# A change to a kernel

A Trainium2 kernel in raw Bass. Each change is traced through the code before it is run; then its result is given, and at the end why.

## The inputs

From the reference program:

~~~python
D_MODEL = 1024
BATCH = 1
SEQ = 512
DEPTH = 1
LRU_WIDTH = 512
LRU_BLOCKS = 8
LRU_BLOCK_DIM = LRU_WIDTH // LRU_BLOCKS
LRU_CONV = 4
LRU_C = 8.0
N_HEADS = 8
HEAD_DIM = 64
ATT_WIDTH = N_HEADS * HEAD_DIM
MIX_WIDTH = LRU_WIDTH + ATT_WIDTH
IN_WIDTH = 2 * LRU_WIDTH + 3 * ATT_WIDTH
MOBA_BLOCK = 256
MOBA_TOPK = 3
Q_CHUNK = 32
D_FF = 3072
FFN_CONV = 3
PLE_DIM = 256
EPS = 1e-6
NEG = -1e30
kernel_name = "hymba_rglru_moba_convffn_ple"
_drawn_inputs = setup_inputs
def setup_inputs(seed: int = 0) -> dict:
    key = jax.random.key(seed)
    ks = jax.random.split(key, 24)
    f32 = jnp.float32
    def nrm(k, shape, scale):
        return jax.random.normal(k, shape, f32) * scale
    def gain(k, shape):
        return 1.0 + 0.05 * jax.random.normal(k, shape, f32)
    u = jax.random.uniform(ks[9], (DEPTH, LRU_WIDTH), f32, 0.9, 0.999)
    a0 = u ** (1.0 / LRU_C)
    lru_lambda = jnp.log(a0) - jnp.log1p(-a0)
    return {
        "x": nrm(ks[0], (BATCH, SEQ, D_MODEL), 1.0),
        "p": nrm(ks[1], (DEPTH, BATCH, SEQ, PLE_DIM), 1.0),
        "ln_mix": gain(ks[2], (DEPTH, D_MODEL)),
        "w_in": nrm(ks[3], (DEPTH, D_MODEL, IN_WIDTH), D_MODEL ** -0.5),
        "conv_w": nrm(ks[4], (DEPTH, LRU_CONV, LRU_WIDTH), LRU_CONV ** -0.5),
        "conv_b": nrm(ks[5], (DEPTH, LRU_WIDTH), 0.01),
        "gate_a_w": nrm(ks[6], (DEPTH, LRU_BLOCKS, LRU_BLOCK_DIM, LRU_BLOCK_DIM), LRU_BLOCK_DIM ** -0.5),
        "gate_a_b": nrm(ks[7], (DEPTH, LRU_WIDTH), 0.01),
        "gate_x_w": nrm(ks[8], (DEPTH, LRU_BLOCKS, LRU_BLOCK_DIM, LRU_BLOCK_DIM), LRU_BLOCK_DIM ** -0.5),
        "gate_x_b": nrm(ks[10], (DEPTH, LRU_WIDTH), 0.01),
        "lru_lambda": lru_lambda,
        "q_gain": gain(ks[11], (DEPTH, HEAD_DIM)),
        "k_gain": gain(ks[12], (DEPTH, HEAD_DIM)),
        "w_out": nrm(ks[13], (DEPTH, MIX_WIDTH, D_MODEL), MIX_WIDTH ** -0.5),
        "ln_ffn": gain(ks[14], (DEPTH, D_MODEL)),
        "w_up": nrm(ks[15], (DEPTH, D_MODEL, 2 * D_FF), D_MODEL ** -0.5),
        "ffn_conv_w": nrm(ks[16], (DEPTH, FFN_CONV, D_FF), FFN_CONV ** -0.5),
        "ffn_conv_b": nrm(ks[17], (DEPTH, D_FF), 0.01),
        "w_down": nrm(ks[18], (DEPTH, D_FF, D_MODEL), D_FF ** -0.5),
        "ln_ple": gain(ks[19], (DEPTH, D_MODEL)),
        "w_ple_gate": nrm(ks[20], (DEPTH, D_MODEL, D_MODEL), D_MODEL ** -0.5),
        "w_ple_proj": nrm(ks[21], (DEPTH, PLE_DIM, D_MODEL), PLE_DIM ** -0.5),
    }
def setup_inputs(seed=0):
    import zlib
    import numpy as np
    out = dict(_drawn_inputs(seed))
    spreads = {}
    factors = {'gate_a_b': 64.0,
     'gate_x_b': 60.922,
     'q_gain': 6.474,
     'k_gain': 7.162,
     'ffn_conv_b': 8.0,
     'ln_ple': 7.356,
     'conv_b': 2.798}
    for name, (base, spread) in spreads.items():
        noise = np.random.default_rng([zlib.crc32(name.encode()), seed]).standard_normal(out[name].shape)
        drawn = base * np.exp(spread * noise) if base else spread * noise
        out[name] = __import__('jax').numpy.asarray(drawn.astype(out[name].dtype))
    for name, factor in factors.items():
        out[name] = (out[name] * factor).astype(out[name].dtype)
    return out
~~~

## The kernel

This version passes the check below. Parts that the changes do not touch are left out, as marked.

~~~python
from contextlib import ExitStack
import concourse.bass as bass
from concourse import mybir
F32 = mybir.dt.float32
F32R = mybir.dt.float32r
I32 = mybir.dt.int32
ALU = mybir.AluOpType
ACT = mybir.ActivationFunctionType
AX = mybir.AxisListType
P = 128
T = 512
TT = T // P
D = 1024
KD = D // P
LRU = 512
LT = LRU // P
HEADS = 8
DH = 64
PAIRS = HEADS // 2
FF = 3072
FT = FF // P
PLE = 256
EPS = 1e-6
NEG = -1e30
RING = 4
CW = 1024
KB = 1024
C_XL = 0
C_GL = C_XL + LT
C_Q = C_GL + LT
C_K = C_Q + 4
C_V = C_K + 4
C_OL = C_V + 4
C_OA = C_OL + 4
C_UP = C_OA + 4
C_DN = C_UP + 2 * FT
C_PP = C_DN + 3 * KD
C_PG = C_PP + 2
N_CHUNKS = C_PG + 8
V_LN_MIX, V_CONV_W, V_CONV_B, V_BA, V_BX, V_LAM = 0, 8, 24, 28, 32, 36
V_LN_FFN, V_LN_PLE, V_QG, V_KG, NA = 40, 48, 56, 57, 58
V_FCW, V_FCB, NB = 58, 58 + 3 * FT, 4 * FT
NV = NA + NB
SCORES = ([((0, 3, 4, 0), (1, 3, 5, 0)), ((0, 1, 6, 0),)],
          [((0, 2, 4, 0), (1, 2, 5, 0)), ((0, 0, 4, 384), (1, 0, 5, 384)), ((1, 1, 6, 0),)])
STEPS = 2 * PAIRS
V_ORDER = (3, 0, 1, 2)
TURNED = [(0, 0, 512, (0,)), (512, 1, 512, (1, 3)), (1024, 2, 256, (2,))]
PV_BANK = 7
TEND = 0
FILL_BANK = [3, 7, 3, 3, 3, 3, 3, 3]
OA_BANK = [3, 4, 5, 6, 0, 1, 2, 7]
S_OFF = {3: 0, 2: 512, 0: 896, 1: 1024}
PT_OFF = {0: 0, 1: 512, 3: 896, 2: 1024}
S_COLS = 1280
def slope(h):
    return 2.0 ** (-8.0 * (h + 1) / HEADS)
def build(nc, x, x_t, p_t, lead_in, weights, vectors, gates, out):
    with ExitStack() as ctx:
        arena = 203 * KB
        base = [nc.sbuf_base + 31 & ~31]
        def at(name, shape, offset, dt=F32):
            return nc.alloc_sbuf_tensor_at(name, shape, dt, offset=base[0] + offset)
        def sem(name):
            return ctx.enter_context(nc.semaphore(name))
# ... lines 66 to 69 left out
        uhi = at("uhi", [P, KD, T], 64 * KB, F32R)
        ulo = at("ulo", [P, KD, T], 80 * KB, F32R)
        BIG = 96 * KB
# ... lines 73 to 85 left out
        qkThi = [at("qThi", [P, PAIRS, T], BIG + 76 * KB, F32R), at("kThi", [P, PAIRS, T], BIG + 84 * KB, F32R)]
        qkTlo = [at("qTlo", [P, PAIRS, T], 207 * KB, F32R), at("kTlo", [P, PAIRS, T], BIG, F32R)]
# ... lines 88 to 97 left out
        TMP = 192 * KB
# ... lines 99 to 112 left out
        lead = at("lead", [P, KD + 2 * P], TMP + 6 * KB)
        junk = [at("junk0", [P, D], TMP + 2 * KB), at("junk1", [P, D], 207 * KB)]
        ptok = at("ptok", [P, 2, T], 207 * KB)
        pThi = at("pThi", [P, 2, T], 211 * KB, F32R)
        pTlo = at("pTlo", [P, 2, T], 215 * KB, F32R)
        ss1, rstd1 = (small[:, 4 * i:4 * i + 4] for i in range(2))
        z4, az4, e4, w4, s4, q4, h4 = (small[:, 16 + 4 * i:20 + 4 * i] for i in range(7))
        lam4 = vec[:, V_LAM:V_LAM + LT]
        spe4 = at("spe4", [P, LT], C0 + 2304)
        hb8 = at("hb8", [P, 2 * LT], C0 + 2336)
        assert C0 + 2400 + 160 <= 207 * KB and base[0] + 219 * KB <= nc.sbuf_usable_end
        def parts(st):
            return [part for group in SCORES[st % 2] for part in group]
        def parts_upto(st):
            return sum(len(parts(i)) for i in range(st))
        bank = [ctx.enter_context(nc.psum_tensor(f"bank{i}", [P, 512], F32)) for i in range(8)]
        mbank = [bank[i] for i in (3, 4, 0, 1, 2, 5, 6, 7)]
        slab_in = [sem(f"slab_in{k}") for k in range(KD)]
        raw_in = [sem(f"raw_in{s}") for s in range(RING)]
        w_hi, w_lo = sem("w_hi"), sem("w_lo")
        chunk_done = sem("chunk_done")
        x_in = [sem(f"x_in{j}") for j in range(TT)]
        vec_in, gw_in, p_in = sem("vec_in"), sem("gw_in"), sem("p_in")
        half_in = [sem(f"half_in{k}") for k in range(KD + 1)]
        half_hi, half_lo, xl_done = sem("half_hi"), sem("half_lo"), sem("xl_done")
        ident_ok, dist_ok, pool_step = sem("ident_ok"), sem("dist_ok"), sem("pool_step")
        sp_step, sp_ok = sem("sp_step"), sem("sp_ok")
        exp_lam, exp_ok_lru, row_sq = sem("exp_lam"), sem("exp_ok_lru"), sem("row_sq")
        u_hi, u_lo = sem("u_hi"), sem("u_lo")
        ss_step, ms_ok, std_ok, rstd_ok = sem("ss_step"), sem("ms_ok"), sem("std_ok"), sem("rstd_ok")
        diag_ok, bc_done, rbc_ok = sem("diag_ok"), sem("bc_done"), sem("rbc_ok")
        lx_ok = sem("lx_ok")
        xs_ok, tap_ok, conv_step, gs_ok, gelu_ok = (sem(n) for n in ("xs_ok", "tap_ok", "conv_step", "gs_ok", "gelu_ok"))
        gw_hi, gw_lo, xc_hi, xc_lo = sem("gw_hi"), sem("gw_lo"), sem("xc_hi"), sem("xc_lo")
        gates_done, r_ok, i_ok, tanh_ok, sqrt_ok = (sem(n) for n in ("gates_done", "r_ok", "i_ok", "tanh_ok", "sqrt_ok"))
        den_ok, lru_step, y_ok, y_hi, y_lo = (sem(n) for n in ("den_ok", "lru_step", "y_ok", "y_hi", "y_lo"))
        sq_ok, red_ok, qk_step, qk_ms, qk_std, qk_norm_ok = (
            sem(n) for n in ("sq_ok", "red_ok", "qk_step", "qk_ms", "qk_std", "qk_norm_ok"))
        qk_t, qkT_hi, qkT_lo = sem("qk_t"), sem("qkT_hi"), sem("qkT_lo")
        v_hi, v_lo, qg_ok = sem("v_hi"), sem("v_lo"), sem("qg_ok")
        s_done, logit_ok, exp_ok, rinv_ok, prob_ok, top_ok = (
            sem(n) for n in ("s_done", "logit_ok", "exp_ok", "rinv_ok", "prob_ok", "top_ok"))
        pt_done, prT_hi, prT_lo, pv_done = (sem(n) for n in ("pt_done", "prT_hi", "prT_lo", "pv_done"))
        pv_moved, att_ok, att_hi, att_lo = (sem(n) for n in ("pv_moved", "att_ok", "att_hi", "att_lo"))
        half_done = sem("half_done")
        part_ok = sem("part_ok")
        res_add = sem("res_add")
        sqr, acc_ok, sos_done = sem("sqr"), sem("acc_ok"), sem("sos_done")
        g_out, f_tap, f_conv, f_gelu, v_out, f_prod, act_hi, act_lo = (
            sem(n) for n in ("g_out", "f_tap", "f_conv", "f_gelu", "v_out", "f_prod", "act_hi", "act_lo"))
        p_hi, p_lo, pp_done, pp_ok = (sem(n) for n in ("p_hi", "p_lo", "pp_done", "pp_ok"))
        last_done = sem("last_done")
# ... lines 165 to 167 left out
        def _(sp):
            def load(c, s):
                if isinstance(c, int) and c < 2 * RING:
                    sp.wait_ge(half_lo, 2 * (c - RING) + 3)
                else:
                    sp.wait_ge(w_lo, c - (2 * RING - 1))
                sp.dma_start(raw[s][:, :], weights[bass.ds(c * P, P), :]).then_inc(raw_in[s], 16)
            def load_slab(k):
                sp.dma_start(res[:, k, :], x_t[:, k, :]).then_inc(slab_in[k], 16)
            def load_x(j):
                sp.dma_start(xtok[:, j, :], x[j * P:(j + 1) * P, :]).then_inc(x_in[j], 16)
            def load_half(k):
                half_cols = slice((k % 2) * LRU, (k % 2 + 1) * LRU)
                sp.dma_start(raw[k // 2][:, half_cols], weights[(k // 2) * P:(k // 2 + 1) * P, half_cols]).then_inc(half_in[k], 16)
# ... lines 182 to 219 left out
            for half in range(2):
                c = slice(half * (T // 2), (half + 1) * (T // 2))
                sp.wait_ge(fin_ok, KD + half)
                sp.dma_start(out[:, KD - 1, c], fin[:, KD - 1, c]).then_inc(out_done, 16)
            sp.wait_ge(out_done, 16 * (KD + 1))
        @block.gpsimd
        def _(pool):
            nc.gpsimd.memset(ident[:, :], 0.0).then_inc(pool_step, 1)
            pool.wait_ge(pool_step, 1)
            nc.gpsimd.affine_select(out=ident[:, :], in_=ident[:, :], compare_op=ALU.not_equal, fill=1.0, base=0,
                                    pattern=[[-1, P]], channel_multiplier=1).then_inc(ident_ok, 1)
            nc.gpsimd.memset(ones[:, :], 1.0).then_inc(ident_ok, 1)
            nc.gpsimd.iota(iota[:, :], pattern=[[1, T]], base=-(T - P), channel_multiplier=-1).then_inc(pool_step, 1)
            pool.wait_ge(pool_step, 2)
            nc.gpsimd.tensor_copy(dist[:, :], iota[:, :]).then_inc(pool_step, 1)
            pool.wait_ge(pool_step, 3)
            nc.gpsimd.affine_select(out=dist[:, :], in_=dist[:, :], compare_op=ALU.is_ge, fill=NEG, base=T - P,
                                    pattern=[[-1, T]], channel_multiplier=1).then_inc(dist_ok, 1)
            def lo_part(c, s):
                pool.wait_ge(w_hi, c - (RING - 1))
                nc.gpsimd.tensor_tensor(wlo[s][:, 0:CW // 2], raw[s][:, 0:CW // 2], whi[s][:, 0:CW // 2].bitcast(F32), ALU.subtract)
                nc.gpsimd.tensor_tensor(wlo[s][:, CW // 2:CW], raw[s][:, CW // 2:CW], whi[s][:, CW // 2:CW].bitcast(F32),
                                        ALU.subtract).then_inc(w_lo, 1)
            for n in range(KD + 1):
                k = max(n - 1, 0)
                w = slice(n * 2 * P, (n + 1) * 2 * P) if n < 2 else slice((k % 2) * LRU, (k % 2 + 1) * LRU)
                pool.wait_ge(half_hi, n + 1)
                nc.gpsimd.tensor_tensor(wlo[k // 2][:, w], raw[k // 2][:, w] if n else lead[:, KD:KD + 2 * P],
                                        whi[k // 2][:, w].bitcast(F32), ALU.subtract).then_inc(half_lo, 1)
            for c in range(RING, 2 * RING):
                lo_part(c, c % RING)
            pool.wait_ge(gw_hi, 1)
            nc.gpsimd.tensor_tensor(gwlo[:, :, :, :], gw[:, :, :, :], gwhi[:, :, :, :].bitcast(F32), ALU.subtract).then_inc(gw_lo, 1)
            with pool.Fori(2, C_OA // RING) as i:
                for s in range(RING):
                    lo_part(s + i * RING, s)
            def att_split(pair):
                pool.wait_ge(att_ok, 2 * pair + 2)
                pool.wait_ge(att_hi, pair + 1)
                nc.gpsimd.tensor_tensor(mixlo[:, LT + pair, :], tmp[:, 3, :], mixhi[:, LT + pair, :].bitcast(F32),
                                        ALU.subtract).then_inc(att_lo, 1)
            def both_parts(c, s):
                pool.wait_ge(raw_in[s], 16 * (c // RING))
                pool.wait_ge(chunk_done, c - (RING - 1))
                nc.gpsimd.tensor_copy(whi[s][:, :], raw[s][:, :]).then_inc(w_hi, 1)
                lo_part(c, s)
            both_parts(C_OA, 0)
            both_parts(C_OA + 1, 1)
            att_split(0)
            both_parts(C_OA + 2, 2)
            att_split(1)
            both_parts(C_OA + 3, 3)
            att_split(2)
            with pool.Fori(C_UP // RING, N_CHUNKS // RING) as i:
                for s in range(RING):
                    lo_part(s + i * RING, s)
            for c in range(N_CHUNKS // RING * RING, N_CHUNKS):
                lo_part(c, c % RING)
        @block.scalar
        def _(act):
            act.dma_start(lead[:, :], lead_in[:, :]).then_inc(half_in[0], 16)
            def hi_part(c, s, use_done=True):
                act.wait_ge(raw_in[s], (c - s) * (16 // RING) if not isinstance(c, int) else 16 * (c // RING))
                if use_done:
                    act.wait_ge(chunk_done, c - (RING - 1))
                nc.scalar.activation(whi[s][:, :], raw[s][:, :], ACT.Copy).then_inc(w_hi, 1)
            def square_x(j):
                act.wait_ge(x_in[j], 16)
                if j:
                    act.wait_ge(row_sq, j - 1)
                nc.scalar.activation(junk[0][:, :], xtok[:, j, :], ACT.Square, accum_out=ss1[:, j:j + 1]).then_inc(row_sq, 1)
            def norm_x(c):
                act.wait_ge(slab_in[c], 16)
                nc.scalar.activation(uhi[:, c, :], res[:, c, :], ACT.Copy,
                                     scale=lead[:, c:c + 1]).then_inc(u_hi, 1)
            def hi_half(k):
                h = slice((k % 2) * LRU, (k % 2 + 1) * LRU)
                act.wait_ge(half_in[k], 16)
                nc.scalar.activation(whi[k // 2][:, h], raw[k // 2][:, h], ACT.Copy).then_inc(half_hi, 1)
# ... lines 299 to 303 left out
            for k in range(1, KD):
                norm_x(k)
                hi_half(k)
                if k == 4:
                    act.wait_ge(sp_step, 1)
                    nc.scalar.activation(e4, az4, ACT.Exp, scale=-1.0).then_inc(exp_lam, 1)
                    square_x(0)
            square_x(2)
# ... lines 312 to 320 left out
            def tap(m):
                act.wait_ge(xs_ok, m + 1)
                nc.scalar.activation(bank[m][:, :], lq[:, m, :], ACT.Identity,
                                     bias=vec[:, V_CONV_B + m:V_CONV_B + m + 1],
                                     scale=vec[:, V_CONV_W + 3 * LT + m:V_CONV_W + 3 * LT + m + 1]).then_inc(tap_ok, 1)
            def keep_conv(m):
                act.wait_ge(conv_step, 3 * (m + 1))
                if m < 2:
                    nc.scalar.activation(xchi[:, m, :], bank[m][:, :], ACT.Copy).then_inc(xc_hi, 1)
                nc.scalar.activation(lx[:, m, :], bank[m][:, :], ACT.Copy).then_inc(lx_ok, 1)
            def hi_conv(m):
                act.wait_ge(lx_ok, m + 1)
                act.wait_ge(gates_done, m - 1)
                nc.scalar.activation(xchi[:, m % 2, :], lx[:, m, :], ACT.Copy).then_inc(xc_hi, 1)
# ... lines 335 to 353 left out
            for m in range(LT):
# ... lines 355 to 361 left out
                act.wait_ge(conv_step, 3 * (m + 1))
                nc.scalar.activation(lq[:, m, :], lt[:, m, :], ACT.Exp, bias=spe4[:, m:m + 1], scale=spe4[:, m:m + 1]).then_inc(exp_ok_lru, 1)
                act.wait_ge(exp_ok_lru, m + 1)
                nc.scalar.activation(lt[:, m, :], lt[:, m, :], ACT.Tanh, bias=sp4[:, m:m + 1], scale=sp4[:, m:m + 1]).then_inc(tanh_ok, 1)
                hi_part(12 + m, m)
            def qk_squares(w):
                act.wait_ge(rstd_ok, 1)
                act.wait_ge(chunk_done, C_Q + 4 * (w + 1))
                for j in range(TT):
                    if w:
                        act.wait_ge(red_ok, j + 1)
                    nc.scalar.activation(tmp[:, j, :], bank[4 * w + j][:, :], ACT.Square, scale=rstd1[:, j:j + 1]).then_inc(sq_ok, 1)
            def qk_sqrt(w):
                act.wait_ge(qk_ms, w + 1)
                nc.scalar.activation(ssq[:, w, :], ssq[:, w, :], ACT.Sqrt).then_inc(qk_std, 1)
            def qk_turned(w):
                if w == 0:
                    act.wait_ge(qg_ok, HEADS)
                for r in range(PAIRS):
                    act.wait_ge(qk_t, PAIRS * w + r + 1)
                    gain = qg4[:, r:r + 1] if w == 0 else vec[:, V_KG:V_KG + 1]
                    nc.scalar.activation(qkThi[w][:, r, :], bank[4 * w + r][:, :], ACT.Copy, scale=gain).then_inc(qkT_hi, 1)
            qk_squares(0)
            for m in range(LT):
                act.wait_ge(den_ok, m + 1)
                nc.scalar.activation(lt[:, m, :], lt[:, m, :], ACT.Sqrt, scale=0.25).then_inc(sqrt_ok, 1)
            qk_sqrt(0)
            hi_part(16, 0)
            hi_part(17, 1)
            qk_turned(0)
            hi_part(18, 2)
            hi_part(19, 3)
            qk_squares(1)
            qk_sqrt(1)
            for m in range(LT):
                act.wait_ge(y_ok, m + 1)
                nc.scalar.activation(mixhi[:, m, :], lq[:, m, :], ACT.Copy).then_inc(y_hi, 1)
            hi_part(20, 0)
            hi_part(21, 1)
            qk_turned(1)
            hi_part(22, 2)
            hi_part(23, 3)
            def exps(st):
                for n, (e, i, _, _) in enumerate(parts(st)):
                    v = prob[(2 * (st // 2) + e) % 4][:, S_OFF[i]:S_OFF[i] + (i + 1) * P]
                    act.wait_ge(logit_ok, parts_upto(st) + n + 1)
                    nc.scalar.activation(v, v, ACT.Exp, bias=sm[:, st % 2, n:n + 1], scale=-1.0,
                                         accum_out=sm[:, st % 2, 10 + n:11 + n]).then_inc(exp_ok, 1)
            def top_scale(st):
                act.wait_ge(rinv_ok, st + 1)
                for n, (e, i, _, _) in enumerate(parts(st)):
                    if i >= TT - 2:
                        v = prob[(2 * (st // 2) + e) % 4][:, S_OFF[i]:S_OFF[i] + (i + 1) * P]
                        nc.scalar.activation(v, v, ACT.Copy, scale=sm[:, st % 2, 15 + n:16 + n]).then_inc(top_ok, 1)
            act.wait_ge(chunk_done, C_V + 4)
            for j in V_ORDER:
                nc.scalar.activation(vs[:, j, :, 0:DH], bank[j][:, :].rearrange("p (h d) -> p h d", d=DH), ACT.Copy,
                                     scale=rstd1[:, j:j + 1]).then_inc(v_hi, 1)
            def move_values(h):
                act.wait_ge(pv_done, h + 1)
                if h:
                    act.wait_ge(att_ok, h)
                to, of = DH * (h % 2), DH * (1 - h % 2)
                nc.scalar.activation(tmp[to:to + DH, 2, :], bank[PV_BANK][of:of + DH, :], ACT.Copy).then_inc(pv_moved, 1)
            def hi_att(pair):
                act.wait_ge(att_ok, 2 * pair + 2)
                nc.scalar.activation(mixhi[:, LT + pair, :], tmp[:, 3, :], ACT.Copy).then_inc(att_hi, 1)
            exps(0)
            top_scale(0)
            exps(1)
            top_scale(1)
            for h in range(HEADS):
                for part, (c0, b, w, _) in enumerate(TURNED):
                    act.wait_ge(pt_done, 3 * h + part + 1)
                    if h >= 2 and part == 0:
                        act.wait_ge(pv_done, h - 1)
                    nc.scalar.activation(prThi[h % 2][:, c0:c0 + w], bank[b][:, 0:w], ACT.Copy).then_inc(prT_hi, 1)
                if h:
                    move_values(h - 1)
# ... lines 441 to 448 left out
            def norm_hi(m):
                act.wait_ge(res_add, m + 1)
                nc.scalar.activation(uhi[:, m, :], res[:, m, :], ACT.Copy,
                                     scale=vec[:, m + V_LN_FFN:m + V_LN_FFN + 1]).then_inc(u_hi, 1)
            def square(m):
                if m >= 4:
                    act.wait_ge(acc_ok, m - 3)
                nc.scalar.activation(tmp[:, m % 4, :], res[:, m, :], ACT.Square).then_inc(sqr, 1)
# ... lines 457 to 501 left out
            def keep_pp(n):
                for t in range(TT):
                    if t < TT - 1:
                        act.wait_ge(pp_done, 3 * n + t + 1)
                    else:
                        act.wait_ge(chunk_done, C_PP + n + 1)
                    nc.scalar.activation(pp[:, 4 * n + t, :], mbank[4 * n + t][:, :], ACT.Copy).then_inc(pp_ok, 1)
            def sigmoid(n, m, c):
                act.wait_ge(gate_ok, n + 1)
                nc.scalar.activation(sg[:, m, c], sg[:, m, c], ACT.Sigmoid).then_inc(sig_ok, 1)
# ... lines 512 to 524 left out
        def _(dve):
            V = nc.vector
            def split_u(m, n, gain):
                dve.wait_ge(u_hi, n + 1)
                V.scalar_tensor_tensor(ulo[:, m, :], res[:, m, :],
                                       lead[:, m:m + 1] if gain == V_LN_MIX else vec[:, m + gain:m + gain + 1], uhi[:, m, :].bitcast(F32),
                                       ALU.mult, ALU.subtract).then_inc(u_lo, 1)
# ... lines 532 to 542 left out
            def step(ins):
                ins.then_inc(sp_step, 1)
                steps[0] += 1
                dve.wait_ge(sp_step, steps[0])
# ... lines 547 to 572 left out
            def conv(m):
                dve.wait_ge(tap_ok, m + 1)
                for k in range(1, 4):
                    w = V_CONV_W + (3 - k) * LT + m
                    V.scalar_tensor_tensor(bank[m][:, k:T], lq[:, m, 0:T - k], vec[:, w:w + 1], bank[m][:, k:T],
                                           ALU.mult, ALU.add).then_inc(conv_step, 1)
                    dve.wait_ge(conv_step, 3 * m + k)
            def scale_x(m):
                if m < LT - 1:
                    dve.wait_ge(xl_done, m + 1)
                else:
                    dve.wait_ge(chunk_done, LT)
                V.tensor_tensor(lq[:, m, :], bank[m][:, :], rbc[:, :], ALU.mult).then_inc(xs_ok, 1)
            def lo_conv(m):
                dve.wait_ge(xc_hi, m + 1)
                if m < 2:
                    dve.wait_ge(lx_ok, m + 1)
                V.tensor_tensor(xclo[:, m % 2, :], bank[m][:, :] if m < 2 else lx[:, m, :], xchi[:, m % 2, :].bitcast(F32),
                                ALU.subtract).then_inc(xc_lo, 1)
            def scale_g(m):
                dve.wait_ge(chunk_done, C_GL + m + 1)
                V.tensor_tensor(lg[:, m, :], bank[4 + m][:, :], rbc[:, :], ALU.mult).then_inc(gs_ok, 1)
# ... lines 595 to 610 left out
            def lru_next(ins):
                ins.then_inc(lru_step, 1)
                n_step[0] += 1
                dve.wait_ge(lru_step, n_step[0])
            def den(m):
                dve.wait_ge(i_ok, m + 1)
                dve.wait_ge(lx_ok, m + 1)
                lru_next(V.scalar_tensor_tensor(li[:, m, :], li[:, m, :], 1.0, lx[:, m, :], ALU.add, ALU.mult))
                dve.wait_ge(tanh_ok, m + 1)
                V.scalar_tensor_tensor(lx[:, m, :], lq[:, m, :], 1.0, lt[:, m, :], ALU.add, ALU.mult).then_inc(den_ok, 1)
                dve.wait_ge(den_ok, m + 1)
                lru_next(V.tensor_scalar(lx[:, m, :], lx[:, m, :], -1.0, 1.0, ALU.mult, ALU.add))
            def scan(m):
                dve.wait_ge(sqrt_ok, m + 1)
                lru_next(V.scalar_tensor_tensor(lt[:, m, :], lq[:, m, :], 1.0, lt[:, m, :], ALU.add, ALU.mult))
                lru_next(V.memset(lt[:, m, 0:1], 0.5))
                lru_next(V.tensor_tensor(li[:, m, :], li[:, m, :], lt[:, m, :], ALU.mult))
                lru_next(V.tensor_tensor_scan(lt[:, m, :], lx[:, m, :], li[:, m, :], 0.0, ALU.mult, ALU.add))
                dve.wait_ge(gelu_ok, m + 1)
                V.tensor_tensor(lq[:, m, :], lt[:, m, :], lg[:, m, :], ALU.mult).then_inc(y_ok, 1)
            def y_split(m):
                dve.wait_ge(y_hi, m + 1)
                V.tensor_tensor(mixlo[:, m, :], lq[:, m, :], mixhi[:, m, :].bitcast(F32), ALU.subtract).then_inc(y_lo, 1)
            def qk_sums(w):
                for j in range(TT):
                    dve.wait_ge(sq_ok, TT * w + j + 1)
                    V.tensor_reduce(ssq[:, w, j * HEADS:(j + 1) * HEADS], tmp[:, j, :].rearrange("p (h d) -> p h d", d=DH),
                                    AX.X, ALU.add).then_inc(red_ok, 1)
                dve.wait_ge(red_ok, TT * (w + 1))
                V.tensor_scalar(ssq[:, w, :], ssq[:, w, :], 1.0 / DH, EPS, ALU.mult, ALU.add).then_inc(qk_ms, 1)
            def qk_scale(w):
                dve.wait_ge(qk_std, w + 1)
                V.reciprocal(ssq[:, w, :], ssq[:, w, :]).then_inc(qk_step, 1)
                dve.wait_ge(qk_step, 2 * w + 1)
                v = ssq[:, w, :].rearrange("p (j h) -> p j h", h=HEADS)
                V.tensor_tensor(v, v, rstd1.unsqueeze(2).to_broadcast([P, TT, HEADS]), ALU.mult).then_inc(qk_step, 1)
                dve.wait_ge(qk_step, 2 * w + 2)
                for j in range(TT):
                    r = ssq[:, w, j * HEADS:(j + 1) * HEADS].unsqueeze(2).to_broadcast([P, HEADS, DH])
                    V.tensor_tensor(qk_tok[w][:, j, :].rearrange("p (h d) -> p h d", d=DH),
                                    bank[4 * w + j][:, :].rearrange("p (h d) -> p h d", d=DH), r, ALU.mult).then_inc(qk_norm_ok, 1)
            def qk_split(w):
                for r in range(PAIRS):
                    dve.wait_ge(qkT_hi, PAIRS * w + r + 1)
                    gain = qg4[:, r:r + 1] if w == 0 else vec[:, V_KG:V_KG + 1]
                    V.scalar_tensor_tensor(qkTlo[w][:, r, :], bank[4 * w + r][:, :], gain,
                                           qkThi[w][:, r, :].bitcast(F32), ALU.mult, ALU.subtract).then_inc(qkT_lo, 1)
# ... lines 658 to 678 left out
            def logits(st):
                if st == 0:
                    dve.wait_ge(dist_ok, 1)
                    dve.wait_ge(qk_norm_ok, 2 * TT)
                    dve.wait_ge(qk_t, 2 * PAIRS)
                p = st // 2
                dve.wait_ge(s_done, st + 1)
                if p >= 2:
                    dve.wait_ge(pt_done, 3 * (2 * p - 2))
                for n, (e, i, b, c0) in enumerate(parts(st)):
                    w = (i + 1) * P
                    V.tensor_tensor_reduce(prob[(2 * p + e) % 4][:, S_OFF[i]:S_OFF[i] + w], bank[b][:, c0:c0 + w],
                                           dist[:, (TT - 1 - i) * P:T], -slope(2 * p + e), -3.0 * NEG, ALU.add, ALU.min,
                                           sm[:, st % 2, n:n + 1]).then_inc(logit_ok, 1)
            def normalise(st):
                dve.wait_ge(exp_ok, parts_upto(st + 1))
                k = len(parts(st))
                V.reciprocal(sm[:, st % 2, 15:15 + k], sm[:, st % 2, 10:10 + k]).then_inc(rinv_ok, 1)
                dve.wait_ge(rinv_ok, st + 1)
                for n, (e, i, _, _) in enumerate(parts(st)):
                    if i >= TT - 2:
                        continue
                    v = prob[(2 * (st // 2) + e) % 4][:, S_OFF[i]:S_OFF[i] + (i + 1) * P]
                    V.tensor_scalar(v, v, sm[:, st % 2, 15 + n:16 + n], None, ALU.mult).then_inc(prob_ok, 1)
            def add_lru(m):
                if m % 2:
                    dve.wait_ge(chunk_done, C_OL + m // 2 + 1)
                else:
                    dve.wait_ge(half_done, m // 2 + 1)
                V.tensor_tensor(res[:, m, :], res[:, m, :], bank[FILL_BANK[m]][:, :], ALU.add).then_inc(part_ok, 1)
            def v_split(n):
                j = V_ORDER[n]
                dve.wait_ge(v_hi, n + 1)
                V.scalar_tensor_tensor(vs[:, j, :, DH:2 * DH], bank[j][:, :].rearrange("p (h d) -> p h d", d=DH), rstd1[:, j:j + 1],
                                       vs[:, j, :, 0:DH].bitcast(F32), ALU.mult, ALU.subtract).then_inc(v_lo, 1)
            v_split(0)
            logits(0)
            for n in range(1, TT):
                v_split(n)
            add_lru(0)
            normalise(0)
            logits(1)
            add_lru(1)
            normalise(1)
            def att_split(pair):
                dve.wait_ge(att_ok, 2 * pair + 2)
                dve.wait_ge(att_hi, pair + 1)
                V.tensor_tensor(mixlo[:, LT + pair, :], tmp[:, 3, :], mixhi[:, LT + pair, :].bitcast(F32),
                                ALU.subtract).then_inc(att_lo, 1)
            def add_values(h):
                dve.wait_ge(pv_moved, h + 1)
                if h % 2 == 0 and h:
                    dve.wait_ge(att_lo, h // 2)
                r = slice(DH * (h % 2), DH * (h % 2 + 1))
                V.tensor_tensor(tmp[r, 3, :], bank[PV_BANK][r, :], tmp[r, 2, :], ALU.add).then_inc(att_ok, 1)
            for h in range(HEADS):
# ... lines 735 to 738 left out
                for part, (c0, b, w, _) in enumerate(TURNED):
                    dve.wait_ge(prT_hi, 3 * h + part + 1)
                    V.tensor_tensor(prTlo[h % 2][:, c0:c0 + w], bank[b][:, 0:w], prThi[h % 2][:, c0:c0 + w].bitcast(F32),
                                    ALU.subtract).then_inc(prT_lo, 1)
# ... lines 743 to 748 left out
            def add_square(m):
                dve.wait_ge(sqr, m + 1)
                if m == 0:
                    V.tensor_copy(acc[:, :], tmp[:, 0, :]).then_inc(acc_ok, 1)
                else:
                    dve.wait_ge(acc_ok, m)
                    V.tensor_tensor(acc[:, :], acc[:, :], tmp[:, m % 4, :], ALU.add).then_inc(acc_ok, 1)
            dve.wait_ge(part_ok, KD)
            for s in range(4):
                dve.wait_ge(chunk_done, C_OA + s + 1)
                for m in (2 * s, 2 * s + 1):
                    V.tensor_tensor(res[:, m, :], res[:, m, :], bank[OA_BANK[m]][:, :], ALU.add).then_inc(res_add, 1)
# ... lines 761 to 795 left out
            def down(i, m):
                dve.wait_ge(chunk_done, i * 12 + (C_DN + 3 * m + 3))
                V.tensor_tensor(res[:, i * 4 + m, :], res[:, i * 4 + m, :], mbank[4 + m][:, :], ALU.add).then_inc(res_add, 1)
                dve.wait_ge(u_hi, i * 4 + (2 * KD + m + 1))
                V.scalar_tensor_tensor(ulo[:, i * 4 + m, :], res[:, i * 4 + m, :], vec[:, bass.ds(i * 4 + (V_LN_PLE + m), 1)],
                                       uhi[:, i * 4 + m, :].bitcast(F32), ALU.mult, ALU.subtract).then_inc(u_lo, 1)
                dve.wait_ge(sqr, i * 4 + (KD + m + 1))
                dve.wait_ge(acc_ok, i * 4 + (KD + m))
                V.tensor_tensor(acc[:, :], acc[:, :], tmp[:, 2 + m % 2, :], ALU.add).then_inc(acc_ok, 1)
# ... lines 805 to 818 left out
            def finish(n, m, c, source):
                V.tensor_tensor(sg[:, m, c], source, rbc[:, c], ALU.mult).then_inc(gate_ok, 1)
                dve.wait_ge(pp_ok, m + 1)
                dve.wait_ge(sig_ok, n + 1)
                V.tensor_tensor(sg[:, m, c], sg[:, m, c], pp[:, m, c], ALU.mult).then_inc(mul_ok, 1)
                dve.wait_ge(mul_ok, n + 1)
                V.tensor_tensor(fin[:, m, c], sg[:, m, c], res[:, m, c], ALU.add).then_inc(fin_ok, 1)
# ... lines 826 to 832 left out
        def _(pe):
            mm = nc.tensor.matmul
            def three(o, ahi, alo, bhi, blo, start, stop):
                mm(o, ahi, bhi, start=start, stop=False)
                mm(o, ahi, blo, start=False, stop=False)
                return mm(o, alo, bhi, start=False, stop=stop)
            def channels(c, s, o, vhi, vlo, k0, n_k, start, stop, w0=0, done=True, before=None):
                pe.wait_ge(w_lo, c - (RING - 1))
                for k in range(n_k):
                    if before:
                        before(k)
                    w = slice((w0 + k) * P, (w0 + k + 1) * P)
                    last = three(o, whi[s][:, w], wlo[s][:, w], vhi[:, k0 + k, :], vlo[:, k0 + k, :],
                                 start and k == 0, stop and k == n_k - 1)
                if done:
                    last.then_inc(chunk_done, 1)
            def tokens(c, s, o, vhi, vlo, k0, start, stop, rows=None):
                pe.wait_ge(w_lo, c - (RING - 1))
                for j in range(TT):
                    for k in range(2):
                        t, w = slice(j * P, (j + 1) * P), slice(k * T, (k + 1) * T)
                        last = three(o[j][:, :], vhi[:, k0 + k, t], vlo[:, k0 + k, t], whi[s][:, w], wlo[s][:, w],
                                     start and k == 0, stop and k == 1)
                    if j == TT - 1:
                        last.then_inc(chunk_done, 1)
                    elif rows:
                        last.then_inc(rows, 1)
# ... lines 860 to 878 left out
            def x_lru_last(m):
                for k in (KD - 2, KD - 1):
                    if m == 0:
                        pe.wait_ge(u_lo, k + 1)
                        pe.wait_ge(half_lo, k + 2)
                    w = slice((k % 2) * LRU + m * P, (k % 2) * LRU + (m + 1) * P)
                    last = three(bank[m][:, :], whi[3][:, w], wlo[3][:, w], uhi[:, k, :], ulo[:, k, :], False, k == KD - 1)
                last.then_inc(xl_done if m < LT - 1 else chunk_done, 1)
            def row_scale():
                pe.wait_ge(ident_ok, 2)
                pe.wait_ge(diag_ok, TT)
                mm(bank[7][:, :], ones[:, :], tmp[:, 3, :], start=True, stop=True).then_inc(bc_done, 1)
            pe.wait_ge(ident_ok, 1)
            for n in range(14):
# ... lines 893 to 895 left out
            for m in range(LT):
                x_lru_last(m)
            before = {0: lambda k: row_scale() if k == 4 else None, 3: lambda k: pe.wait_ge(rbc_ok, 1) if k == 0 else None}
            for m in range(LT):
                channels(C_GL + m, m, bank[4 + m][:, :], uhi, ulo, 0, KD, True, True, before=before.get(m))
            pe.wait_ge(gw_lo, 1)
            for s in range(4):
# ... lines 903 to 906 left out
                for g in range(2):
                    last = three(bank[4 + 2 * (s % 2) + g][:, :], gwhi[:, g, s, :], gwlo[:, g, s, :],
                                 xchi[:, s % 2, :], xclo[:, s % 2, :], True, True)
                last.then_inc(gates_done, 1)
                if s == 0:
                    pe.wait_ge(lx_ok, LT)
                    pe.wait_ge(xc_lo, 2)
                tokens(C_Q + s, s, bank[0:4], uhi, ulo, 2 * s, s == 0, s == 3)
            def turn(w):
                pe.wait_ge(qk_norm_ok, TT * (w + 1))
                for r in range(PAIRS):
                    for j in range(TT):
                        last = nc.tensor.transpose(bank[4 * w + r][:, j * P:(j + 1) * P],
                                                   qk_tok[w][:, j, r * P:(r + 1) * P], ident[:, :])
                    last.then_inc(qk_t, 1)
            pe.wait_ge(i_ok, LT)
            for s in range(4):
                tokens(C_K + s, s, bank[4:8], uhi, ulo, 2 * s, s == 0, s == 3)
                if s == 2:
                    turn(0)
            pe.wait_ge(qkT_lo, PAIRS)
            for s in range(4):
                tokens(C_V + s, s, bank[0:4], uhi, ulo, 2 * s, s == 0, s == 3)
                if s == 2:
                    turn(1)
            def scores(st):
                p = st // 2
                if st:
                    pe.wait_ge(logit_ok, parts_upto(st))
                    pe.wait_ge(qkT_lo, PAIRS + p + 1)
                for group in SCORES[st % 2]:
                    for term in range(3):
                        for e, i, b, c0 in group:
                            if st == 0 and term == 0:
                                pe.wait_ge(qkT_lo, PAIRS + b - 3)
                            r, w = slice(DH * e, DH * (e + 1)), (i + 1) * P
                            q = (qkThi, qkTlo, qkThi)[term][0][r, p, i * P:w]
                            k = (qkThi, qkThi, qkTlo)[term][1][r, p, 0:w]
                            last = mm(bank[b][:, c0:c0 + w], q, k, start=term == 0, stop=term == 2)
                last.then_inc(s_done, 1)
            def turn_probs(h):
                pe.wait_ge(prob_ok, 4 * (h // 2 + 1))
                pe.wait_ge(top_ok, 4 * (h // 2 + 1))
                if h:
                    pe.wait_ge(prT_lo, 3 * h)
                for c0, b, _, key_tiles in TURNED:
                    for kt in key_tiles:
                        for i in range(kt, TT):
                            src = prob[h % 4][:, S_OFF[i] + kt * P:S_OFF[i] + (kt + 1) * P]
                            at_ = PT_OFF[kt] - c0 + (i - kt) * P
                            last = nc.tensor.transpose(bank[b][:, at_:at_ + P], src, ident[:, :])
                    last.then_inc(pt_done, 1)
            def values(h):
                pe.wait_ge(prT_lo, 3 * (h + 1))
                if h:
                    pe.wait_ge(att_ok, h)
                else:
                    pe.wait_ge(part_ok, 2)
                for kt in range(TT):
                    w = T - kt * P
                    v = vs[:, kt, h, :]
                    for n, src in enumerate((prThi[h % 2], prTlo[h % 2])):
                        last = mm(bank[PV_BANK][:, kt * P:T], v, src[:, PT_OFF[kt]:PT_OFF[kt] + w],
                                  start=kt == 0 and n == 0, stop=kt == TT - 1 and n == 1)
                last.then_inc(pv_done, 1)
            def out_lru(h):
                c, s = C_OL + h // 2, h // 2
                pe.wait_ge(w_lo, c - (RING - 1))
                pe.wait_ge(y_lo, LT)
                pe.wait_ge(v_lo, 1)
                if h == 1:
                    pe.wait_ge(qkT_lo, 2 * PAIRS)
                if h >= 2:
                    pe.wait_ge(part_ok, h if h > 2 else 1)
                for k in range(LT):
                    w = slice(k * 2 * P + (h % 2) * P, k * 2 * P + (h % 2 + 1) * P)
                    last = three(bank[FILL_BANK[h]][:, :], whi[s][:, w], wlo[s][:, w], mixhi[:, k, :], mixlo[:, k, :],
                                 k == 0, k == LT - 1)
                last.then_inc((half_done, chunk_done)[h % 2], 1)
            def out_att(s, tiles):
                pe.wait_ge(w_lo, C_OA + s - (RING - 1))
                for k, half in sorted(((k, half) for k in tiles for half in range(2)), key=lambda o: (o[0] // 2, o[1])):
                    if k == 0 and (s, half) in ((0, 0), (0, 1), (2, 0), (3, 0)):
                        pe.wait_ge(*{(0, 0): (part_ok, KD), (0, 1): (logit_ok, 4 * HEADS), (2, 0): (prT_lo, 3 * HEADS),
                                     (3, 0): (att_ok, HEADS)}[s, half])
                    pe.wait_ge(att_lo, k + 1)
                    w = slice(k * 2 * P + half * P, k * 2 * P + (half + 1) * P)
                    last = three(bank[OA_BANK[2 * s + half]][:, :], whi[s][:, w], wlo[s][:, w],
                                 mixhi[:, LT + k, :], mixlo[:, LT + k, :], k == 0, k == PAIRS - 1)
                if tiles[-1] == PAIRS - 1:
                    last.then_inc(chunk_done, 1)
            for st in range(3):
                scores(st)
                out_lru(st)
            pe.wait_ge(v_lo, TT)
            for h in range(HEADS):
                turn_probs(h)
# ... lines 1004 to 1031 left out
            def channel_sum(k):
                if k == 2:
                    pe.wait_ge(acc_ok, KD)
                    mm(mbank[7][:, :], ones[:, :], acc[:, :], start=True, stop=True).then_inc(sos_done, 1)
# ... lines 1036 to 1057 left out
            def project(n):
                s = (C_PP + n) % RING
                pe.wait_ge(w_lo, C_PP + n - (RING - 1))
                for t in range(TT):
                    if n:
                        pe.wait_ge(res_add, 2 * KD - 3 + t)
                    for k in range(2):
                        w = slice(k * T + t * P, k * T + (t + 1) * P)
                        last = three(mbank[4 * n + t][:, :], whi[s][:, w], wlo[s][:, w], pThi[:, k, :], pTlo[:, k, :],
                                     k == 0, k == 1)
                    last.then_inc(pp_done if t < TT - 1 else chunk_done, 1)
# ... lines 1069 to 1072 left out
            def gate_first(k):
                pe.wait_ge(u_lo, 2 * KD + k + 1)
            def channel_sum_3(k):
                if k == 0:
                    pe.wait_ge(acc_ok, 2 * KD)
                    pe.wait_ge(pp_ok, KD)
                    mm(mbank[7][:, :], ones[:, :], acc[:, :], start=True, stop=True).then_inc(sos_done, 1)
# ... lines 1080 to 1095 left out
def kernel(**inputs):
# ... lines 1097 to 1101 left out
    def chunk(w, r0, nk, c0, width):
        return w[r0:r0 + nk * P, c0:c0 + width].reshape(nk, P, width).transpose(1, 0, 2).reshape(P, nk * width)
    def columns(v):
        return v.reshape(-1, P).T
# ... lines 1106 to 1127 left out
    for name, v in packed.items():
        v = np.ascontiguousarray(v)
        arrays[f"in_{name}"] = v
        args.append(nc.dram_tensor(f"in_{name}", list(v.shape), mybir.dt.from_np(v.dtype), kind="ExternalInput").ap())
    out = nc.dram_tensor("out", [P, KD, T], F32, kind="ExternalOutput").ap()
# ... lines 1133 to 1136 left out
~~~

## The check

Each version is built for the chip and then run in the instruction-level simulator with its race detector on. The run must end, and the outputs must be finite and agree with the reference within bounds. A version can fail by a data race, a semaphore race, a deadlock, NaN or inf, wrong values, a read of memory that it has not written, or a refusal by the build. The simulator fills memory that was never written with NaN and refuses most reads of bytes that still belong to an earlier tile. The race detector takes semaphore waits and drains, with what follows from them, as order. Queue order serves between TensorE's matmuls and transposes, except in the row-tile case below; on another engine it does not order a compute instruction's write after an earlier compute instruction's read, whatever the distance. It also counts as data races, when nothing orders them, two engines on one PSUM bank and 32-partition quadrant, reads included; two matmuls from different row tiles of one tiling mode into one bank and quadrant; and two Pool instructions in which different Q7 cores both read or both write the same 16 partitions, the cores being counted from each operand's start partition. A wait on an engine's compute instruction covers its earlier compute instructions. Most reads of SBUF or PSUM bytes last written under another tensor's name are refused, padding included.

## Change 1, to the kernel above

~~~diff
--- before.py
+++ after.py
@@ -41,14 +41,23 @@
 V_LN_FFN, V_LN_PLE, V_QG, V_KG, NA = 40, 48, 56, 57, 58
 V_FCW, V_FCB, NB = 58, 58 + 3 * FT, 4 * FT
 NV = NA + NB
-SCORES = ([((0, 3, 4, 0), (1, 3, 5, 0)), ((0, 1, 6, 0),)],
-          [((0, 2, 4, 0), (1, 2, 5, 0)), ((0, 0, 4, 384), (1, 0, 5, 384)), ((1, 1, 6, 0),)])
+SCORES = [((e, 3, 4, 0), (1 - e, 2, 5, 0), (1 - e, 1, 6, P), (e, 0, 6, 0)) for e in range(2)]
+def score_order():
+    halves = (((3, 4, 0), (0, 6, 0)), ((1, 6, P), (2, 5, 0)))
+    order = []
+    for half, tiles in enumerate(halves):
+        start = 0
+        for i, b, c0 in tiles:
+            for term in range(3):
+                order.append((start, half, term, i, b, c0))
+                start += (i + 1) * P
+    return [step[1:] for step in sorted(order)]
 STEPS = 2 * PAIRS
-V_ORDER = (3, 0, 1, 2)
+V_ORDER = (0, 1, 2, 3)
 TURNED = [(0, 0, 512, (0,)), (512, 1, 512, (1, 3)), (1024, 2, 256, (2,))]
 PV_BANK = 7
 TEND = 0
-FILL_BANK = [3, 7, 3, 3, 3, 3, 3, 3]
+FILL_BANK = [0, 7, 3, 3, 3, 3, 3, 3]
 OA_BANK = [3, 4, 5, 6, 0, 1, 2, 7]
 S_OFF = {3: 0, 2: 512, 0: 896, 1: 1024}
 PT_OFF = {0: 0, 1: 512, 3: 896, 2: 1024}
@@ -122,7 +131,7 @@
         hb8 = at("hb8", [P, 2 * LT], C0 + 2336)
         assert C0 + 2400 + 160 <= 207 * KB and base[0] + 219 * KB <= nc.sbuf_usable_end
         def parts(st):
-            return [part for group in SCORES[st % 2] for part in group]
+            return SCORES[st % 2]
         def parts_upto(st):
             return sum(len(parts(i)) for i in range(st))
         bank = [ctx.enter_context(nc.psum_tensor(f"bank{i}", [P, 512], F32)) for i in range(8)]
@@ -149,7 +158,7 @@
         sq_ok, red_ok, qk_step, qk_ms, qk_std, qk_norm_ok = (
             sem(n) for n in ("sq_ok", "red_ok", "qk_step", "qk_ms", "qk_std", "qk_norm_ok"))
         qk_t, qkT_hi, qkT_lo = sem("qk_t"), sem("qkT_hi"), sem("qkT_lo")
-        v_hi, v_lo, qg_ok = sem("v_hi"), sem("v_lo"), sem("qg_ok")
+        v_rows, v_hi, v_lo, qg_ok = sem("v_rows"), sem("v_hi"), sem("v_lo"), sem("qg_ok")
         s_done, logit_ok, exp_ok, rinv_ok, prob_ok, top_ok = (
             sem(n) for n in ("s_done", "logit_ok", "exp_ok", "rinv_ok", "prob_ok", "top_ok"))
         pt_done, prT_hi, prT_lo, pv_done = (sem(n) for n in ("pt_done", "prT_hi", "prT_lo", "pv_done"))
@@ -263,11 +272,15 @@
                 pool.wait_ge(chunk_done, c - (RING - 1))
                 nc.gpsimd.tensor_copy(whi[s][:, :], raw[s][:, :]).then_inc(w_hi, 1)
                 lo_part(c, s)
+            pool.wait_ge(prob_ok, 4)
             both_parts(C_OA, 0)
+            pool.wait_ge(prob_ok, 6)
             both_parts(C_OA + 1, 1)
             att_split(0)
+            pool.wait_ge(prob_ok, 10)
             both_parts(C_OA + 2, 2)
             att_split(1)
+            pool.wait_ge(prob_ok, 14)
             both_parts(C_OA + 3, 3)
             att_split(2)
             with pool.Fori(C_UP // RING, N_CHUNKS // RING) as i:
@@ -400,7 +413,8 @@
             hi_part(21, 1)
             qk_turned(1)
             hi_part(22, 2)
-            hi_part(23, 3)
+            act.wait_ge(sp_ok, 3)
+            nc.scalar.activation(e4, az4, ACT.Exp, scale=-1.0)
             def exps(st):
                 for n, (e, i, _, _) in enumerate(parts(st)):
                     v = prob[(2 * (st // 2) + e) % 4][:, S_OFF[i]:S_OFF[i] + (i + 1) * P]
@@ -413,10 +427,14 @@
                     if i >= TT - 2:
                         v = prob[(2 * (st // 2) + e) % 4][:, S_OFF[i]:S_OFF[i] + (i + 1) * P]
                         nc.scalar.activation(v, v, ACT.Copy, scale=sm[:, st % 2, 15 + n:16 + n]).then_inc(top_ok, 1)
-            act.wait_ge(chunk_done, C_V + 4)
-            for j in V_ORDER:
+            for n, j in enumerate(V_ORDER):
+                if n < TT - 1:
+                    act.wait_ge(v_rows, n + 1)
+                else:
+                    act.wait_ge(chunk_done, C_V + 4)
                 nc.scalar.activation(vs[:, j, :, 0:DH], bank[j][:, :].rearrange("p (h d) -> p h d", d=DH), ACT.Copy,
                                      scale=rstd1[:, j:j + 1]).then_inc(v_hi, 1)
+            hi_part(23, 3)
             def move_values(h):
                 act.wait_ge(pv_done, h + 1)
                 if h:
@@ -711,10 +729,10 @@
                 dve.wait_ge(v_hi, n + 1)
                 V.scalar_tensor_tensor(vs[:, j, :, DH:2 * DH], bank[j][:, :].rearrange("p (h d) -> p h d", d=DH), rstd1[:, j:j + 1],
                                        vs[:, j, :, 0:DH].bitcast(F32), ALU.mult, ALU.subtract).then_inc(v_lo, 1)
-            v_split(0)
+            for n in range(TT - 1):
+                v_split(n)
             logits(0)
-            for n in range(1, TT):
-                v_split(n)
+            v_split(TT - 1)
             add_lru(0)
             normalise(0)
             logits(1)
@@ -926,7 +944,7 @@
                     turn(0)
             pe.wait_ge(qkT_lo, PAIRS)
             for s in range(4):
-                tokens(C_V + s, s, bank[0:4], uhi, ulo, 2 * s, s == 0, s == 3)
+                tokens(C_V + s, s, bank[0:4], uhi, ulo, 2 * s, s == 0, s == 3, rows=v_rows if s == 3 else None)
                 if s == 2:
                     turn(1)
             def scores(st):
@@ -934,21 +952,22 @@
                 if st:
                     pe.wait_ge(logit_ok, parts_upto(st))
                     pe.wait_ge(qkT_lo, PAIRS + p + 1)
-                for group in SCORES[st % 2]:
-                    for term in range(3):
-                        for e, i, b, c0 in group:
-                            if st == 0 and term == 0:
-                                pe.wait_ge(qkT_lo, PAIRS + b - 3)
-                            r, w = slice(DH * e, DH * (e + 1)), (i + 1) * P
-                            q = (qkThi, qkTlo, qkThi)[term][0][r, p, i * P:w]
-                            k = (qkThi, qkThi, qkTlo)[term][1][r, p, 0:w]
-                            last = mm(bank[b][:, c0:c0 + w], q, k, start=term == 0, stop=term == 2)
+                for half, term, i, b, c0 in score_order():
+                    if st == 0 and term == 0:
+                        pe.wait_ge(qkT_lo, PAIRS + b - 3)
+                    e = half if st % 2 == 0 else 1 - half
+                    r, w = slice(DH * e, DH * (e + 1)), (i + 1) * P
+                    q = (qkThi, qkTlo, qkThi)[term][0][r, p, i * P:w]
+                    k = (qkThi, qkThi, qkTlo)[term][1][r, p, 0:w]
+                    last = mm(bank[b][:, c0:c0 + w], q, k, start=term == 0, stop=term == 2)
                 last.then_inc(s_done, 1)
             def turn_probs(h):
                 pe.wait_ge(prob_ok, 4 * (h // 2 + 1))
                 pe.wait_ge(top_ok, 4 * (h // 2 + 1))
                 if h:
                     pe.wait_ge(prT_lo, 3 * h)
+                else:
+                    pe.wait_ge(part_ok, 1)
                 for c0, b, _, key_tiles in TURNED:
                     for kt in key_tiles:
                         for i in range(kt, TT):
@@ -973,11 +992,14 @@
                 c, s = C_OL + h // 2, h // 2
                 pe.wait_ge(w_lo, c - (RING - 1))
                 pe.wait_ge(y_lo, LT)
-                pe.wait_ge(v_lo, 1)
-                if h == 1:
+                if h == 0:
+                    pe.wait_ge(v_lo, 1)
+                elif h == 1:
                     pe.wait_ge(qkT_lo, 2 * PAIRS)
-                if h >= 2:
-                    pe.wait_ge(part_ok, h if h > 2 else 1)
+                elif h == 2:
+                    pe.wait_ge(v_lo, TT)
+                else:
+                    pe.wait_ge(part_ok, h)
                 for k in range(LT):
                     w = slice(k * 2 * P + (h % 2) * P, k * 2 * P + (h % 2 + 1) * P)
                     last = three(bank[FILL_BANK[h]][:, :], whi[s][:, w], wlo[s][:, w], mixhi[:, k, :], mixlo[:, k, :],
~~~

### Trace

1. The hunks in order.
   - Constants: `SCORES` becomes four parts per step over banks 4, 5 and 6. A new `score_order()` fixes the matmul order, `V_ORDER` becomes (0,1,2,3), and `FILL_BANK[0]` goes from 3 to 0.
   - `parts(st)` returns the flat list.
   - New semaphore `v_rows`.
   - Pool: four waits on `prob_ok` (4, 6, 10, 14) among the `both_parts` calls.
   - Scalar: `hi_part(23, 3)` moves behind the V copies. A wait on `sp_ok` and an `Exp` into `e4` take its place. The V copies wait on `v_rows` 1 to 3, then on `chunk_done` 20.
   - Vector: three `v_split` calls run before `logits(0)`, one after.
   - TensorE: the last V chunk increments `v_rows`. `scores` follows `score_order()`. `turn_probs(0)` gains `part_ok` 1, and the waits of `out_lru` are rearranged.

2. Part lists. Even step: (0,3,bank 4,0), (1,2,bank 5,0), (1,1,bank 6,128), (0,0,bank 6,0). Odd step: the same with e swapped. In `scores`, `e = half if st % 2 == 0 else 1 - half`. Half 0 holds i=3 and i=0, half 1 holds i=1 and i=2. Even: i=3,0 use e=0 and i=1,2 use e=1. Odd: the reverse. The loop agrees with `parts`. Columns in bank 6 are 0:128 and 128:384, disjoint.

3. Counts. `parts_upto` grows by 4 per step; formerly 3 and 5 per pair. After eight steps it is 32, which meets `logit_ok, 4 * HEADS`. Per step two parts have i>=2 (`top_ok`) and two have i<2 (`prob_ok`). After two steps both are 4, as `turn_probs(0)` asks; after eight both are 16. The `sm` columns n, 10+n and 15+n with n up to 3 do not overlap.

4. `score_order()` by hand. Half 0: i=3 at 0, 512, 1024, then i=0 at 1536, 1664, 1792. Half 1: i=1 at 0, 256, 512, then i=2 at 768, 1152, 1536. Sorted: i3 t0, i1 t0, i1 t1, i3 t1, i1 t2, i2 t0, i3 t2, i2 t1, i0 t0, i2 t2, i0 t1, i0 t2. Within each tile the terms are 0, 1, 2, so `start` and `stop` are well placed. In bank 6, i1 t2 is issued before the `start=True` of i0 t0. The clear of the bank's bits therefore comes after the last accumulation of i=1 in issue order, and the numbers survive if that order holds.

5. Does it hold, and is sharing bank 6 permitted? At st=0, i=1 reads `qkThi[0][64:128, ...]`, row tile at 64. i=0 reads partitions 0:64, row tile at 0. Both are 64 rows deep, one tiling mode. Both write `bank[6]` on all 128 partitions, so every quadrant is common. The Trainium skill's PSUM page says that different row tiles may not access one bank at the same time, that software must synchronise them, and that disjoint columns do not help.
   Between i1 t2 (fifth) and i0 t0 (ninth) the stream holds i2 t0, i3 t2 and i2 t1, all 64-row matmuls, plus for st=0 `pe.wait_ge(qkT_lo, ...)`. Those waits ask for 5 (bank 4), 7 (bank 6) and 6 (bank 5). Vector increments `qkT_lo` after reading turned K, which has no dependence on these score matmuls. The only increment from the step is `last.then_inc(s_done, 1)`, after the twelfth. No wait stands between the two row tiles' writes to bank 6. Issue distance in cycles is all that separates them, and the check does not take queue order across row tiles. This is a race on bank 6.

6. Did the former layout have it? Formerly bank 4 held only e=0 and bank 5 only e=1, and bank 6 held one e per step. The change of e in bank 6 between steps lay behind `pe.wait_ge(logit_ok, parts_upto(st))`. Logits wait on `s_done`, so that chain orders the tiles. In the new version the change of e in banks 4 and 5 from step to step is closed by the same chain; the mixing inside a step in bank 6 has no such chain. At st=1 the sides swap (i=1 from e=0, i=0 from e=1) with the same gap, and so on up to st=7.

7. V path. `tokens(C_V + 3, ...)` increments `v_rows` after j=0,1,2 and `chunk_done` to 20 after j=3. Scalar reads bank 0 at `v_rows` 1 while TensorE writes bank 1; the banks differ. Vector reads bank j after `v_hi` n+1, so after Scalar's read. `hi_part(23, 3)` needs `chunk_done` 20, which the preceding copy already met. Its raw and `whi` slot 3 were last used by chunk 19, the V chunk just finished. `out_lru(0)` to `out_lru(2)` need chunks 20 and 21 only, so the move creates no circle there.

8. Banks of the fill. `out_lru(0)` writes bank 0 after `v_lo` 1, which is `v_split(0)` of bank 0, itself after `v_hi` 1. `out_lru(1)` writes bank 7 after `qkT_lo` 8. `out_lru(2)` writes bank 3 after `v_lo` 4, all V reads done. For h=3, `part_ok` 3 covers `add_lru(2)` of bank 3. `turn_probs(0)` overwrites bank 0 after `part_ok` 1, which is `add_lru(0)`. These close.

9. Could Vector and TensorE stall? `scores(0)` needs `qkT_lo` 7, given before `v_split`. The first three `v_split` calls need Scalar's first three copies, which need only `v_rows`. `logits(0)` needs `s_done` 1, then `v_split(3)` gives `v_lo` 4 for `out_lru(2)`. `scores(1)` needs `logit_ok` 4, given by `logits(0)`. No circle. `prob` reuse at st=4 waits `pt_done` 6, covering heads 0 and 1, the users of both buffers the step writes.

10. The Pool waits: `prob_ok` 4 and 6 follow steps 1 and 2, 10 and 14 follow steps 4 and 6. Whether TensorE wants chunk 26 or 27 before issuing those scores depends on lines left out of the head loop. The same holds for `sp_ok` 3 and the readers of `e4`, in omitted lines of the Vector block. Neither can precede the first score step as a proven fault.

11. Weighing. The certain fault is the unordered pair of row tiles in bank 6, present already in `scores(0)` and independent of timing, since the detector counts order only through waits. The values would likely come out right in issue order, so the forecast is a reported race and not wrong numbers. The Pool waits leave a smaller, unprovable risk of a stall later on.

Verdict before the run: it fails with a data race (chance of passing: 7 in 100).

### Result

The version failed with a data race.

~~~text
PsumBankConflict: PSUM bank conflict (core 0): PE WRITE(bank6) and the earlier PE WRITE(bank6) both use PSUM bank 6, partitions 0-31, and nothing orders them: the earlier instruction is PE instruction #556 and engine PE is only synchronized with PE instructions through #523. PSUM collision: two Tensor Engine matmuls from different row tiles (stationary operands at SBUF partitions 64 and 0, tiling mode 64x128) write the same PSUM bank quadrant (partitions 0-127 and 0-127) without ordering. The PE array runs different row tiles of one tiling mode concurrently; on trn2 this is NRT error 1004 (PSUM_COLLISION) at 4 or more fp32 columns per matmul and silently wrong sums at 1-2 columns.
Prior Instruction I-2755 :  PE Matmult out=[dt.float32@bank6_set+128:[[512, 128], [1, 256]]] in=[dt.float32r@kTlo_86_set+131072:[[2048, 64], [1, 256]], dt.float32r@qThi_83_set+131200:[[2048, 64], [1, 128]]] start_tensor_calc=False stop_tensor_calc=True tile_size=(64, 128) tile_position=(64, 0) 
Current Instruction I-2761 :  PE Matmult wait:S[qkT_lo]>=7 out=[dt.float32@bank6_set:[[512, 128], [1, 128]]] in=[dt.float32r@kThi_84_set:[[2048, 64], [1, 128]], dt.float32r@qThi_83_set:[[2048, 64], [1, 128]]] start_tensor_calc=True stop_tensor_calc=False tile_size=(64, 128) tile_position=(0, 0) 
~~~

## Trying a fix

Step 5 found this: I-2755, PE #556, is the i=1 term 2 matmul at `bank6_set+128`, row tile 64; I-2761 is the i=0 term 0 matmul, row tile 0. Its `qkT_lo` 7 orders neither. A completion wait between them keeps the balanced halves and three banks.

~~~diff
--- before.py
+++ after.py
@@ -160,4 +160,5 @@
         qk_t, qkT_hi, qkT_lo = sem("qk_t"), sem("qkT_hi"), sem("qkT_lo")
         v_rows, v_hi, v_lo, qg_ok = sem("v_rows"), sem("v_hi"), sem("v_lo"), sem("qg_ok")
+        tile_ok = sem("tile_ok")
         s_done, logit_ok, exp_ok, rinv_ok, prob_ok, top_ok = (
             sem(n) for n in ("s_done", "logit_ok", "exp_ok", "rinv_ok", "prob_ok", "top_ok"))
@@ -956,4 +957,6 @@
                     if st == 0 and term == 0:
                         pe.wait_ge(qkT_lo, PAIRS + b - 3)
+                    if i == 0 and term == 0:
+                        pe.wait_ge(tile_ok, st + 1)
                     e = half if st % 2 == 0 else 1 - half
                     r, w = slice(DH * e, DH * (e + 1)), (i + 1) * P
@@ -961,4 +964,6 @@
                     k = (qkThi, qkThi, qkTlo)[term][1][r, p, 0:w]
                     last = mm(bank[b][:, c0:c0 + w], q, k, start=term == 0, stop=term == 2)
+                    if i == 1 and term == 2:
+                        last.then_inc(tile_ok, 1)
                 last.then_inc(s_done, 1)
             def turn_probs(h):
~~~

Each step increments `tile_ok` once, on the fifth matmul, and waits for `st + 1` before the ninth, so all of i=1 in bank 6 is complete before i=0 starts. The next step's increment follows that wait, and no circle arises. `s_done` stays on the twelfth. One more semaphore is needed. The remaining risk lies in the earlier V copies, the `e4` write and the Pool's `prob_ok` waits, which rest partly on left-out lines; they weigh less than the clear cure. Chance of passing: 83 in 100.

The patched version passed the check.

The run confirms that the `tile_ok` wait gives the check the missing order in all eight steps and that the check reports no second fault; the patched version was not run on a chip. The patch cures the fault. It gives up only the freedom of i=0's first term, and of what stands behind it in TensorE's queue, to start before i=1's last has ended, and keeps the change's halves and banks.

## Why change 1 failed

The rule that decides the case is in the message and on the Trainium skill's PSUM page: different row tiles may not write one bank and quadrant together, and software must order them. Before the change bank 6 held one e per step, and the `logit_ok` wait lay between steps.

Whether a chip is harmed is not run. A real overlap gives an error at these widths. However, i3 t2 runs on i=0's row tile before i0 t0, and the skill's TensorE page says matmuls start and end in program order, so this spacing may keep the writes apart by timing alone.

The trace in hindsight. The trace's forecast was right. Step 5 decided it, and step 6 rightly names the old protection. Step 10 rested on left-out lines (the head loop, and the readers of `e4`), and step 8's h=3 case depends on calls that are not printed. The patched version keeps the Pool waits and the extra `Exp`, so the possible stall of steps 10 and 11 does not occur in the simulator. Step 11 says too much with "the detector counts order only through waits": the check also takes drains, and queue order between TensorE's matmuls and transposes except across row tiles of one tiling mode in one bank and quadrant, which is the exception that applies here.

To carry over. When a change lets matmuls from different row tiles of one tiling mode write one PSUM bank and 32-partition quadrant, list the start partition of each matmul's operands per bank. Wherever the row tile changes, look for a wait that covers the earlier matmul's completion, directly or through a chain, or for an explicit drain on TensorE between the two, even if the columns are disjoint and other matmuls lie between.
